# Two-layer network: convolution mixer, gated delta rule, squared-ReLU MLPs, final norm

A Trainium2 kernel in Tile, and a series of changes to it. Each change is traced through the code, then its result is given.

The kernel handles 1,024 tokens as two halves of 512 columns. TensorE multiplies by weight tiles that `weights` splits into a rounded part and a remainder, while VectorE, ScalarE and GpSimd run norms, convolution taps and gates. Generators in `behind` (norms, convolutions and two `delta` lanes) advance at each `tick()`, so their instructions interleave with the dense products, and the framework derives every wait from the recorded reads and writes. SBUF is divided among the pools `cp`, `wp`, `hp`, `ap`, `gp` and `sp`, entered in that order, and PSUM among `pm` with three banks and `pg` with five. The Trainium skill, in "SBUF — State Buffer", gives a trn2 partition 224 KiB less a 16 KiB descriptor scratch, which is 208 KiB or 212,992 bytes.

## The inputs

The reference program's inputs, by name, type and shape:

~~~text
x: float32 [1, 1024, 1024]
norm_mix_g: float32 [2, 1024]
norm_ffn_g: float32 [2, 1024]
final_norm_g: float32 [1024]
cv_w_pw1: float32 [1, 1024, 2048]
cv_b_pw1: float32 [1, 2048]
cv_w_dw: float32 [1, 31, 1024]
cv_b_dw: float32 [1, 1024]
cv_ln_g: float32 [1, 1024]
cv_ln_b: float32 [1, 1024]
cv_w_pw2: float32 [1, 1024, 1024]
cv_b_pw2: float32 [1, 1024]
gdn_w_in: float32 [1, 1024, 4112]
gdn_conv_w: float32 [1, 4, 3072]
gdn_a_log: float32 [1, 8]
gdn_dt_bias: float32 [1, 8]
gdn_norm_g: float32 [1, 128]
gdn_w_out: float32 [1, 1024, 1024]
mlp_w1: float32 [2, 1024, 4096]
mlp_w2: float32 [2, 4096, 1024]
~~~

## The kernel

This version passes the check below.

~~~python
from contextlib import ExitStack
import concourse.bass as bass
import concourse.tile as tile
from concourse import mybir
from concourse.masks import make_identity
F32 = mybir.dt.float32
F32R = mybir.dt.float32r
AF = mybir.ActivationFunctionType
ALU = mybir.AluOpType
PSUM = bass.MemoryType.PSUM
DRAM = bass.MemoryType.DRAM
P = 128
D = 1024
S = 1024
KC = D // P
HT = S // 2
NCH = HT // P
H = 8
NQ = 4
CW = 31
CP = CW - 1
EPS = 1e-6
HG = 2
CONV = ((("v", 1), ("a", 2), ("v", 1), ("a", 2), ("v", 1), ("a", 2), ("v", 1), ("s", 1)),
        (("v", 1), ("p", 1), ("v", 1), ("p", 1), ("v", 1), ("p", 1), ("v", 1), ("v", 1)))
SHARED = 19
INV = 6
IJ = 2
LANE = 40
WB = 2
AHEAD = 3
PRIO = 300
UY = 2
HB = 10
AB = 16
GB = 27
NB = 6
LNB = 1
def body(tc, a, out):
    with ExitStack() as ctx:
        _body(ctx, tc, a, out)
def _body(ctx, tc, a, out):
    nc = tc.nc
    cp = ctx.enter_context(tc.tile_pool(name="cp", bufs=1))
    wp = ctx.enter_context(tc.tile_pool(name="wp", bufs=2))
    hp = ctx.enter_context(tc.tile_pool(name="hp", bufs=HB))
    ap_ = ctx.enter_context(tc.tile_pool(name="ap", bufs=AB))
    gp = ctx.enter_context(tc.tile_pool(name="gp", bufs=GB))
    sp = ctx.enter_context(tc.tile_pool(name="sp", bufs=1))
    pm = ctx.enter_context(tc.tile_pool(name="pm", bufs=3, space=PSUM))
    pg = ctx.enter_context(tc.tile_pool(name="pg", bufs=5, space=PSUM))
    dp = ctx.enter_context(tc.tile_pool(name="dp", bufs=1, space=DRAM))
    def const(shape, name, val=None, dt=F32):
        t = cp.tile(shape, dt, tag=name, name=name)
        if val is not None:
            nc.gpsimd.memset(t, val)
        return t
    mean_w = const([P, P], "mean_w", 1.0 / D)
    ones = const([P, P], "ones", 1.0)
    eps = const([P, 1], "eps", EPS)
    ident = const([P, P], "ident")
    make_identity(nc, ident)
    triu = const([P, P], "triu")
    nc.gpsimd.affine_select(out=triu, in_=ones, pattern=[[1, P]], compare_op=ALU.is_ge,
                            fill=0.0, base=0, channel_multiplier=-1)
    tril = const([P, P], "tril")
    nc.gpsimd.affine_select(out=tril, in_=ones, pattern=[[-1, P]], compare_op=ALU.is_ge,
                            fill=0.0, base=-1, channel_multiplier=1)
    vec = const([P, a["vec"].shape[1]], "vec")
    nc.sync.dma_start(vec, a["vec"])
    col = {}
    n = 0
    for name, w in VEC:
        col[name] = vec[:, n:n + w]
        n += w
    def g_tile(name, shape=(P, HT), dt=F32):
        t = gp.tile([P, HT + 32], dt, tag="g", name=name)
        return t
    def split(dst, src):
        nc.scalar.activation(out=dst[:, 0, :], in_=src, func=AF.Copy)
        nc.vector.tensor_tensor(out=dst[:, 1, :], in0=src, in1=dst[:, 0, :].bitcast(F32),
                                op=ALU.subtract)
    def t_tile(name):
        return wp.tile([P, HT], F32, tag="t", name=name, bufs=3)
    def act_tile(name):
        return ap_.tile([P, 2, HT], F32R, tag="act", name=name)
    def weights(src, name, n=KC * P):
        if n < KC * P:
            raw = wp.tile([P, KC * P], F32, tag="raw", name=f"raw_{name}")
            nc.sync.dma_start(raw[:, :n], src)
            r3 = raw[:, :n].rearrange("p (k m) -> p k m", k=KC)
            both = wp.tile([P, KC * P], F32R, tag="wh", name=f"wh_{name}", bufs=WB)
            b4 = both.rearrange("p (k i m) -> p k i m", k=KC, i=2)
            nc.scalar.activation(out=b4[:, :, 0], in_=r3, func=AF.Copy)
            nc.vector.tensor_tensor(out=b4[:, :, 1], in0=r3, in1=b4[:, :, 0].bitcast(F32),
                                    op=ALU.subtract)
            return both, None
        raw = wp.tile([P, KC * P], F32, tag="raw", name=f"raw_{name}")[:, :n]
        nc.sync.dma_start(raw, src)
        wh = wp.tile([P, KC * P], F32R, tag="wh", name=f"wh_{name}", bufs=WB)[:, :n]
        wl = wp.tile([P, KC * P], F32R, tag="wl", name=f"wl_{name}", bufs=WB)[:, :n]
        nc.scalar.activation(out=wh, in_=raw, func=AF.Copy)
        nc.vector.tensor_tensor(out=wl, in0=raw, in1=wh.bitcast(F32), op=ALU.subtract)
        return wh, wl
    behind = []
    def tick():
        for g in list(behind):
            if next(g, "end") == "end":
                behind.remove(g)
    def start(g):
        behind.append(g)
        return g
    def finish(*gs):
        gs = list(gs)
        while gs:
            for g in list(gs):
                if next(g, "end") == "end":
                    gs.remove(g)
                    if g in behind:
                        behind.remove(g)
    def product(wh, wl, act, name, m=P, cols=slice(0, HT)):
        ps = pm.tile([P, HT], F32, tag="mm", name=f"ps_{name}")
        o = ps[:, cols]
        for k in range(KC):
            s = slice(k * P, (k + 1) * P)
            hi, lo = act[k][:, 0, cols], act[k][:, 1, cols]
            last = k == KC - 1
            if wl is None and not last:
                nc.tensor.matmul(o, wh[:, s], hi, start=(k == 0), stop=False)
                nc.tensor.matmul(o[:m], wh[:, k * P:k * P + m], lo, start=False, stop=False)
            elif wl is None:
                nc.tensor.matmul(o[:m], wh[:, k * P:k * P + m], lo, start=False, stop=False)
                nc.tensor.matmul(o, wh[:, s], hi, start=False, stop=True)
            else:
                nc.tensor.matmul(o, wh[:, s], hi, start=(k == 0), stop=False)
                nc.tensor.matmul(o, wh[:, s], lo, start=False, stop=False)
                nc.tensor.matmul(o, wl[:, s], hi, start=False, stop=last)
            if k == 3:
                tick()
        return ps
    plan = order(a)
    split_w = []
    def fetch():
        if plan:
            name, src = plan.pop(0)
            with tc.high_priority(PRIO):
                split_w.append((name, weights(src, name, src.shape[1])))
    def dense(act, name, m=P, cols=slice(0, HT)):
        while len(split_w) < AHEAD and plan:
            fetch()
        was, (wh, wl) = split_w.pop(0)
        assert was == name, (was, name)
        return product(wh, wl, act, name, m, cols)
    def mean(acc, name):
        ps = pg.tile([P, HT], F32, tag="pg", name=f"mean_{name}")
        nc.tensor.matmul(ps, mean_w, acc, start=True, stop=True)
        return ps
    def rstd(ms, name):
        r = g_tile(f"rstd_{name}")[:, :HT]
        nc.scalar.activation(out=r, in_=ms, func=AF.Sqrt, bias=eps[:, 0:1], scale=1.0)
        nc.vector.reciprocal(r, r)
        return r
    def squares(src, name):
        sq = g_tile(f"sq_{name}")[:, :HT]
        nc.scalar.activation(out=sq, in_=src, func=AF.Square)
        return sq
    def sumsq(get, name, acc, eng=nc.vector):
        for k in range(KC):
            sq = squares(get(k), f"{name}{k}")
            if k == 0:
                acc.append(sq)
            else:
                eng.tensor_tensor(out=acc[0], in0=acc[0], in1=sq, op=ALU.add)
            yield
    def norm(get, g, name, act, eng=nc.vector):
        acc = []
        yield from sumsq(get, name, acc, eng)
        ms = mean(acc[0], name)
        yield
        r = rstd(ms, name)
        for k in range(KC):
            y = g_tile(f"y_{name}{k}")[:, :HT]
            nc.vector.scalar_tensor_tensor(out=y, in0=get(k), scalar=g[:, k:k + 1], in1=r,
                                           op0=ALU.mult, op1=ALU.mult)
            act.append(act_tile(f"xn_{name}{k}"))
            split(act[k], y)
            yield
    def norm_later(get, g, name, act):
        for k in range(KC):
            act.append(act_tile(f"xn_{name}{k}"))
            nc.scalar.activation(out=act[k][:, 0, :], in_=get(k), func=AF.Copy, scale=g[:, k:k + 1])
            nc.vector.scalar_tensor_tensor(out=act[k][:, 1, :], in0=get(k), scalar=g[:, k:k + 1],
                                           in1=act[k][:, 0, :].bitcast(F32), op0=ALU.mult,
                                           op1=ALU.subtract)
        acc = None
        for k in range(KC):
            sq = squares(get(k), f"{name}{k}")
            if k == 0:
                acc = sq
            else:
                nc.gpsimd.tensor_tensor(out=acc, in0=acc, in1=sq, op=ALU.add)
        return acc
    hs = [[None] * KC, [None] * KC]
    spill = [None, None]
    def h_tile(name, tag="h"):
        if tag == "g":
            return g_tile(name)[:, :HT]
        return hp.tile([P, HT], F32, tag="h", name=name)
    def x_src(hf, k):
        return a["x"][k * P:(k + 1) * P, hf * HT:(hf + 1) * HT]
    def h_of(hf):
        return lambda k: hs[hf][k]
    def read(src, name):
        t = g_tile(name)[:, :HT]
        nc.sync.dma_start(t, src)
        return t
    def put_away(hf):
        spill[hf] = []
        for k in range(KC):
            s = dp.tile([P, HT], F32, tag=f"hs{hf}{k}", name=f"hs{hf}{k}")
            nc.sync.dma_start(s, hs[hf][k])
            spill[hf].append(s)
    def add_h(hf, o, ps):
        nc.vector.tensor_tensor(out=hs[hf][o], in0=hs[hf][o], in1=ps, op=ALU.add)
    us = [[None] * KC, [None] * KC]
    cs = [[None] * KC, [None] * KC]
    csum = [None, None]
    cparts = [[None] * KC, [None] * KC]
    def pw1(hf, act, cts, acc=None):
        r = None
        for ct in cts:
            pa = dense(act, f"pa{hf}_{ct}")
            if acc is not None and r is None:
                r = rstd(mean(acc, f"p1{hf}"), f"p1{hf}")
            if r is not None:
                xx = t_tile(f"xa{hf}_{ct}")
                nc.vector.tensor_tensor(out=xx, in0=pa, in1=r, op=ALU.mult)
                pa = xx
            tick()
            pb = dense(act, f"pb{hf}_{ct}")
            if r is not None:
                xx = t_tile(f"xb{hf}_{ct}")
                nc.vector.tensor_tensor(out=xx, in0=pb, in1=r, op=ALU.mult)
                pb = xx
            sg = t_tile(f"sg{hf}_{ct}")
            nc.scalar.activation(out=sg, in_=pb, func=AF.Sigmoid,
                                 bias=col["b_pw1"][:, KC + ct:KC + ct + 1])
            u = g_tile(f"u{hf}_{ct}")
            if hf == 0:
                nc.vector.memset(u[:, 0:CP], 0.0)
            else:
                nc.vector.tensor_copy(u[:, 0:CP], carry[:, ct, :])
            nc.vector.scalar_tensor_tensor(out=u[:, CP:CP + HT], in0=pa,
                                           scalar=col["b_pw1"][:, ct:ct + 1], in1=sg,
                                           op0=ALU.add, op1=ALU.mult)
            if hf == 0:
                nc.vector.tensor_copy(carry[:, ct, :], u[:, HT:HT + CP])
            us[hf][ct] = u
            tick()
    carry = sp.tile([P, KC, CP], F32, tag="carry", name="carry")
    def conv_of(hf, kinds):
        return [ct for ct in range(KC) if CONV[hf][ct][0] in kinds]
    def own_taps(hf, ct):
        return {"v": CW, "s": CW - SHARED}.get(CONV[hf][ct][0], 0)
    def tap(ct, j):
        return col["w_dw"][:, ct * CW + j:ct * CW + j + 1]
    def conv_done(hf, ct, c):
        cs[hf][ct] = c
        us[hf][ct] = None
        if csum[hf] is None:
            csum[hf] = c
            return
        s = csum[hf]
        if sum(x is not None for x in cs[hf]) == 2:
            s = g_tile(f"ln{hf}")[:, :HT]
        nc.vector.tensor_tensor(out=s, in0=csum[hf], in1=c, op=ALU.add)
        csum[hf] = s
    def conv_pool(hf):
        for ct in conv_of(hf, "aps"):
            while us[hf][ct] is None:
                yield
            u = us[hf][ct]
            how, pace = CONV[hf][ct]
            j0 = own_taps(hf, ct)
            c = g_tile(f"cp{hf}_{ct}")[:, :HT]
            nc.scalar.activation(out=c, in_=u[:, j0:j0 + HT], func=AF.Identity, scale=tap(ct, j0),
                                 bias=col["b_dw"][:, ct:ct + 1])
            for j in range(j0 + 1, CW):
                t = g_tile(f"cv{hf}_{ct}_{j}")[:, :HT]
                if how == "p":
                    nc.gpsimd.tensor_scalar(out=t, in0=u[:, j:j + HT], scalar1=tap(ct, j),
                                            scalar2=None, op0=ALU.mult)
                else:
                    nc.scalar.activation(out=t, in_=u[:, j:j + HT], func=AF.Copy,
                                         scale=tap(ct, j))
                nc.gpsimd.tensor_tensor(out=c, in0=c, in1=t, op=ALU.add)
                if j % pace == 0:
                    yield
            if j0:
                cparts[hf][ct] = c
            else:
                conv_done(hf, ct, c)
    def conv_vec(hf):
        for ct in conv_of(hf, "vs"):
            while us[hf][ct] is None:
                yield
            u = us[hf][ct]
            n = own_taps(hf, ct)
            acc = pg.tile([P, HT], F32, tag="pg", name=f"ca{hf}_{ct}")
            if n == CW:
                c = g_tile(f"c{hf}_{ct}")[:, :HT]
                nc.vector.tensor_scalar(out=acc, in0=u[:, 0:HT], scalar1=tap(ct, 0),
                                        scalar2=col["b_dw"][:, ct:ct + 1], op0=ALU.mult,
                                        op1=ALU.add)
            else:
                nc.vector.tensor_scalar(out=acc, in0=u[:, 0:HT], scalar1=tap(ct, 0), scalar2=None,
                                        op0=ALU.mult)
            for j in range(1, n):
                nc.vector.scalar_tensor_tensor(out=c if j == CW - 1 else acc, in0=u[:, j:j + HT],
                                               scalar=tap(ct, j), in1=acc, op0=ALU.mult,
                                               op1=ALU.add)
                if j % CONV[hf][ct][1] == 0:
                    yield
            if n < CW:
                while cparts[hf][ct] is None:
                    yield
                c = cparts[hf][ct]
                nc.vector.tensor_tensor(out=c, in0=c, in1=acc, op=ALU.add)
            conv_done(hf, ct, c)
    def layer_norm(hf, act):
        c = cs[hf]
        while any(x is None for x in c):
            yield
        mu = mean(csum[hf], f"lnm{hf}")
        yield
        v = pg.tile([P, HT], F32, tag="pg", name=f"lnv{hf}")
        for k in range(KC):
            nc.vector.tensor_tensor(out=c[k], in0=c[k], in1=mu, op=ALU.subtract)
            sq = squares(c[k], f"ln{hf}{k}")
            if hf and LNB:
                if k:
                    nc.gpsimd.tensor_tensor(out=sq, in0=sq, in1=sq0, op=ALU.add)
                sq0 = sq
                if k == KC - 1:
                    nc.tensor.matmul(v, mean_w, sq, start=True, stop=True)
            elif k % 2 == 0:
                sq0 = sq
            else:
                nc.vector.tensor_tensor(out=sq, in0=sq, in1=sq0, op=ALU.add)
                nc.tensor.matmul(v, mean_w, sq, start=(k == 1), stop=(k == KC - 1))
            yield
        yield
        r = rstd(v, f"ln{hf}")
        for k in range(KC):
            b, g = col["ln_b"][:, k:k + 1], col["ln_g"][:, k:k + 1]
            if k % 2:
                nc.gpsimd.tensor_tensor(out=c[k], in0=c[k], in1=r, op=ALU.mult)
            else:
                nc.vector.scalar_tensor_tensor(out=c[k], in0=c[k], scalar=g, in1=r, op0=ALU.mult,
                                               op1=ALU.mult)
                g = 1.0
            act.append(act_tile(f"la{hf}{k}"))
            nc.scalar.activation(out=act[k][:, 0, :], in_=c[k], func=AF.Silu, bias=b, scale=g)
            nc.scalar.activation(out=c[k], in_=c[k], func=AF.Silu, bias=b, scale=g)
            nc.vector.tensor_tensor(out=act[k][:, 1, :], in0=c[k],
                                    in1=act[k][:, 0, :].bitcast(F32), op=ALU.subtract)
            yield
    def pw2(hf, act):
        for o in range(KC):
            ps = dense(act, f"p2{hf}_{o}")
            x = hs[hf][o]
            if x is None:
                x = read(x_src(hf, o), f"x2{hf}{o}")
                hs[hf][o] = h_tile(f"h{hf}{o}")
            nc.vector.scalar_tensor_tensor(out=hs[hf][o], in0=ps, scalar=col["b_pw2"][:, o:o + 1],
                                           in1=x, op0=ALU.add, op1=ALU.add)
            tick()
    def mlp_hid(l, hf, act, q):
        hid = []
        for o in range(KC):
            ps = dense(act, f"m1_{l}{hf}_{q}{o}")
            t = t_tile(f"mt_{l}{hf}_{q}{o}")
            nc.scalar.activation(out=t, in_=ps, func=AF.Relu)
            nc.scalar.activation(out=t, in_=t, func=AF.Square)
            d = act_tile(f"hid_{l}{hf}_{q}{o}")
            split(d, t)
            hid.append(d)
            tick()
        return hid
    def mlp_out_last(l, hf, hid, q):
        fin = []
        for t in range(2):
            cols = slice(t * HT // 2, (t + 1) * HT // 2)
            for o in range(KC):
                ps = dense(hid, f"m2_{l}{hf}_{q}{o}", cols=cols)
                nc.vector.tensor_tensor(out=hs[hf][o][:, cols], in0=hs[hf][o][:, cols],
                                        in1=ps[:, cols], op=ALU.add)
                tick()
            fin.append(start(final(hf, cols)))
        finish(*fin)
    def mlp_out(l, hf, hid, q, r2=None, os=range(KC)):
        for o in os:
            ps = dense(hid, f"m2_{l}{hf}_{q}{o}")
            if r2 is not None:
                xx = t_tile(f"xo_{l}{hf}_{q}{o}")
                nc.vector.tensor_tensor(out=xx, in0=ps, in1=r2, op=ALU.mult)
                ps = xx
            add_h(hf, o, ps)
            tick()
    def mlp(l, hf, act, qs=range(NQ)):
        for q in qs:
            mlp_out(l, hf, mlp_hid(l, hf, act, q), q)
    CV = 3
    NT = 3 * H
    tails = sp.tile([P, NT, CV], F32, tag="tails", name="tails")
    state = [sp.tile([P, P], F32, tag=f"st{h}", name=f"st{h}") for h in range(H)]
    inverting = []
    cols = {}
    qkv = {}
    zz = {}
    def ab(hf, act):
        ps = dense(act, f"ab{hf}", 64)
        xl = g_tile(f"gq{hf}")[:64, :HT]
        nc.scalar.activation(out=xl, in_=ps[64:], func=AF.Copy)
        nc.vector.tensor_tensor(out=xl, in0=xl, in1=ps[:64], op=ALU.add)
        ps = xl
        gb = g_tile(f"gb{hf}")[:64, :HT]
        x = g_tile(f"gx{hf}")[:32, :HT]
        e = g_tile(f"ge{hf}")[:32, :HT]
        w = g_tile(f"gw{hf}")[:32, :HT]
        l = g_tile(f"gl{hf}")[:32, :HT]
        nc.vector.tensor_scalar(out=x, in0=ps[:32], scalar1=col["dt"][:32], scalar2=None,
                                op0=ALU.add)
        nc.vector.scalar_tensor_tensor(out=e, in0=x, scalar=-1.0, in1=x, op0=ALU.mult, op1=ALU.max)
        nc.scalar.activation(out=e, in_=e, func=AF.Exp, scale=-1.0)
        nc.vector.tensor_scalar(out=w, in0=e, scalar1=1.0, scalar2=None, op0=ALU.add)
        nc.scalar.activation(out=l, in_=w, func=AF.Ln)
        nc.vector.scalar_tensor_tensor(out=w, in0=w, scalar=-1.0, in1=e, op0=ALU.add,
                                       op1=ALU.subtract)
        nc.vector.tensor_tensor(out=l, in0=l, in1=w, op=ALU.subtract)
        nc.vector.scalar_tensor_tensor(out=l, in0=x, scalar=0.0, in1=l, op0=ALU.max, op1=ALU.add)
        na = sp.tile([32, 1], F32, tag=f"na{hf}", name=f"na{hf}")
        nc.scalar.activation(out=na, in_=col["alog"][:32], func=AF.Exp)
        nc.vector.tensor_scalar(out=gb[:32], in0=l, scalar1=na[:, 0:1], scalar2=-1.0,
                                op0=ALU.mult, op1=ALU.mult)
        nc.scalar.activation(out=gb[32:64], in_=ps[32:64], func=AF.Sigmoid)
        pt = pg.tile([P, NCH, 64], F32, tag="pg", name=f"abt{hf}")
        for c in range(NCH):
            nc.tensor.transpose(pt[:, c, :], gb[:, c * P:(c + 1) * P], ident[:64, :64])
        gbt = sp.tile([P, NCH, 64], F32, tag=f"gbt{hf}", name=f"gbt{hf}")
        nc.vector.tensor_copy(gbt, pt)
        pc = pg.tile([P, 2, NCH, H], F32, tag="pg", name=f"gcp{hf}")
        nc.tensor.matmul(pc[:, 0], triu, gbt[:, :, 0:H], start=True, stop=True)
        nc.tensor.matmul(pc[:, 1], ones, gbt[:, :, 0:H], start=True, stop=True)
        names = ["gc", "gl", "eg", "edl", "egl"]
        ct = sp.tile([P, len(names), H, NCH], F32, tag=f"cols{hf}", name=f"cols{hf}")
        cc = {nm: ct[:, i] for i, nm in enumerate(names)}
        nc.vector.tensor_copy(ct[:, 0:2].rearrange("p i h c -> p i c h"), pc)
        nc.vector.tensor_tensor(out=cc["edl"], in0=cc["gl"], in1=cc["gc"], op=ALU.subtract)
        nc.scalar.activation(out=cc["eg"], in_=cc["gc"], func=AF.Exp)
        nc.scalar.activation(out=cc["edl"], in_=cc["edl"], func=AF.Exp)
        nc.scalar.activation(out=cc["egl"], in_=cc["gl"], func=AF.Exp)
        cc["gbt"] = gbt
        pr = pg.tile([H * NCH, P], F32, tag="pg", name=f"gcr{hf}")
        nc.tensor.transpose(pr, ct[:, 0].rearrange("p h c -> p (h c)"), ident)
        gr = sp.tile([H * NCH, P], F32, tag=f"gcs{hf}", name=f"gcs{hf}")
        nc.vector.tensor_copy(gr, pr)
        cc["row"] = dp.tile([H, HT], F32, tag=f"gcd{hf}", name=f"gcd{hf}")
        nc.sync.dma_start(cc["row"].rearrange("h (c t) -> (h c) t", c=NCH), gr)
        cols[hf] = cc
    def gin(hf, act, h):
        for ty in range(4):
            ps = dense(act, f"in{hf}_{h}{ty}")
            y = g_tile(f"iy{hf}_{h}{ty}")[:, :HT]
            if ty < 3:
                t = ty * H + h
                r = g_tile(f"ir{hf}_{h}{ty}")
                if hf == 0:
                    nc.vector.memset(r[:, 0:CV], 0.0)
                else:
                    nc.vector.tensor_copy(r[:, 0:CV], tails[:, t, :])
                nc.scalar.activation(out=r[:, CV:CV + HT], in_=ps, func=AF.Copy)
                if hf == 0:
                    nc.vector.tensor_copy(tails[:, t, :], r[:, HT:HT + CV])
                def w(j):
                    return col["w_sc"][:, t * 4 + j:t * 4 + j + 1]
                nc.vector.tensor_scalar(out=y, in0=r[:, 0:HT], scalar1=w(0), scalar2=None,
                                        op0=ALU.mult)
                for j in range(1, 4):
                    nc.vector.scalar_tensor_tensor(out=y, in0=r[:, j:j + HT], scalar=w(j), in1=y,
                                                   op0=ALU.mult, op1=ALU.add)
                nc.scalar.activation(out=y, in_=y, func=AF.Silu)
            else:
                nc.scalar.activation(out=y, in_=ps, func=AF.Silu)
            s = dp.tile([P, HT], F32, tag=f"sc{hf}_{h}{ty}", name=f"sc{hf}_{h}{ty}")
            nc.sync.dma_start(s, y)
            qkv[hf, h, ty] = s
            tick()
    def bc(x, n=P):
        return x.unsqueeze(2).to_broadcast([P, x.shape[1], n])
    def load(hf, h, ty):
        t = g_tile(f"ld{hf}_{h}{ty}")[:, :HT]
        nc.sync.dma_start(t, qkv[hf, h, ty])
        return t
    def delta(hf, h0, yo):
        hh = range(h0, h0 + HG)
        cc = cols[hf]
        NU = HG * NCH
        nm = f"{hf}_{h0}"
        qT, kT, vT, kd, v1, X, AT = {}, {}, {}, {}, {}, {}, {}
        cl = sp.tile([P, 8, HG, NCH], F32, tag="cl", name=f"cl{nm}", bufs=2)
        ssk, ssq, rec, rk, sk2, nbe, sv, ro = [cl[:, i] for i in range(8)]
        beta = cc["gbt"][:, :, 32 + h0:32 + h0 + HG].rearrange("p c h -> p h c")
        eg = cc["eg"][:, h0:h0 + HG]
        def tok(src, name):
            ps = pg.tile([P, NCH, P], F32, tag="pg", name=f"tk{name}")
            for c in range(NCH):
                nc.tensor.transpose(ps[:, c, :], src[:, c * P:(c + 1) * P], ident)
            return ps
        def sums(ps, dst, name):
            sq = g_tile(f"sqs{name}")[:, :HT]
            nc.scalar.activation(out=sq, in_=ps.rearrange("p c d -> p (c d)"), func=AF.Square)
            nc.vector.tensor_reduce(out=dst, in_=sq.rearrange("p (c d) -> p c d", c=NCH),
                                    op=ALU.add, axis=mybir.AxisListType.X)
        for h in hh:
            kT[h] = load(hf, h, 1)
            qT[h] = load(hf, h, 0)
        yield
        yield
        for i, h in enumerate(hh):
            ps = tok(kT[h], f"k{nm}{h}")
            sums(ps, ssk[:, i], f"k{nm}{h}")
            kd[h] = g_tile(f"kd{nm}{h}")[:, :HT]
            nc.vector.tensor_tensor(out=kd[h].rearrange("p (c d) -> p c d", c=NCH), in0=ps,
                                    in1=bc(cc["edl"][:, h]), op=ALU.mult)
            yield
            sq = g_tile(f"sqq{nm}{h}")[:, :HT]
            nc.scalar.activation(out=sq, in_=qT[h], func=AF.Square)
            ps = pg.tile([P, NCH], F32, tag="pg", name=f"sq{nm}{h}")
            for c in range(NCH):
                nc.tensor.matmul(ps[:, c:c + 1], sq[:, c * P:(c + 1) * P], ones[:, 0:1],
                                 start=True, stop=True)
            nc.vector.tensor_copy(ssq[:, i], ps)
            yield
        nc.vector.tensor_scalar(out=rec, in0=ssk, scalar1=EPS, scalar2=None, op0=ALU.add)
        nc.vector.reciprocal(rec, rec)
        nc.scalar.activation(out=rk, in_=rec, func=AF.Sqrt)
        nc.vector.tensor_tensor(out=sk2, in0=rec, in1=beta, op=ALU.mult)
        nc.vector.tensor_tensor(out=sv, in0=rk, in1=beta, op=ALU.mult)
        nc.vector.scalar_tensor_tensor(out=nbe, in0=sk2, scalar=-1.0, in1=eg, op0=ALU.mult,
                                       op1=ALU.mult)
        xd = dp.tile([NU, 4, 32, 32], F32, tag=f"xd{nm}", name=f"xd{nm}")
        for i, h in enumerate(hh):
            gr = g_tile(f"gr{nm}{h}")[:, :HT]
            nc.sync.dma_start(gr, cc["row"][h].partition_broadcast(P))
            yield
            qe = g_tile(f"qe{nm}{h}")[:, :HT]
            nc.scalar.activation(out=qe, in_=gr, func=AF.Exp)
            e = g_tile(f"e{nm}{h}")[:, :HT]
            e3 = e.rearrange("p (c d) -> p c d", c=NCH)
            nc.vector.tensor_tensor(out=e3, in0=gr.rearrange("p (c d) -> p c d", c=NCH),
                                    in1=bc(cc["gc"][:, h]), op=ALU.subtract)
            nc.vector.scalar_tensor_tensor(out=e, in0=e, scalar=-1.0, in1=e, op0=ALU.mult,
                                           op1=ALU.max)
            nc.scalar.activation(out=e, in_=e, func=AF.Exp, scale=-1.0)
            el = g_tile(f"el{nm}{h}")[:, :HT]
            el3 = el.rearrange("p (c d) -> p c d", c=NCH)
            nc.gpsimd.tensor_tensor(out=el3, in0=e3,
                                    in1=tril.unsqueeze(1).to_broadcast([P, NCH, P]), op=ALU.mult)
            nc.gpsimd.tensor_tensor(out=e3, in0=e3,
                                    in1=triu.unsqueeze(1).to_broadcast([P, NCH, P]), op=ALU.mult)
            yield
            g1 = pg.tile([P, NCH, P], F32, tag="pg", name=f"g1{nm}{h}")
            for c in range(NCH):
                s = slice(c * P, (c + 1) * P)
                nc.tensor.matmul(g1[:, c, :], kT[h][:, s], kT[h][:, s], start=True, stop=True)
            X[h] = g_tile(f"X{nm}{h}")[:, :HT].rearrange("p (c d) -> p c d", c=NCH)
            for c in range(NCH):
                nc.vector.scalar_tensor_tensor(out=X[h][:, c, :], in0=g1[:, c, :],
                                               scalar=sk2[:, i, c:c + 1], in1=el3[:, c, :],
                                               op0=ALU.mult, op1=ALU.mult)
            for b in range(4):
                r = slice(32 * b, 32 * b + 32)
                nc.sync.dma_start(
                    xd[i * NCH:(i + 1) * NCH, b].rearrange("u i j -> i u j"), X[h][r, :, r])
            yield
            g2 = pg.tile([P, NCH, P], F32, tag="pg", name=f"g2{nm}{h}")
            for c in range(NCH):
                s = slice(c * P, (c + 1) * P)
                nc.tensor.matmul(g2[:, c, :], kT[h][:, s], qT[h][:, s], start=True, stop=True)
            nc.gpsimd.tensor_tensor(out=qT[h], in0=qe, in1=qT[h], op=ALU.mult)
            AT[h] = g_tile(f"AT{nm}{h}")[:, :HT]
            nc.vector.tensor_tensor(out=AT[h], in0=g2.rearrange("p c d -> p (c d)"), in1=e,
                                    op=ALU.mult)
            yield
        qe = qT
        while inverting:
            yield
        inverting.append(nm)
        fx = wp.tile([NU * 4, 32, 32], F32, tag="fx", name=f"fx{nm}", bufs=1)
        ft = wp.tile([NU * 4, 32, 32], F32, tag="ft", name=f"ft{nm}", bufs=1)
        nc.sync.dma_start(fx, xd.rearrange("u b i j -> (u b) i j"))
        nc.gpsimd.memset(ft, 0.0)
        nc.gpsimd.memset(ft.rearrange("p i j -> p (i j)")[:, 0:1024:33], 1.0)
        for j in range(31):
            sh = [NU * 4, 31 - j, j + 1]
            fm = wp.tile([NU * 4, 256], F32, tag="fm", name=f"fm{nm}{j}", bufs=2)
            fm = fm[:, :sh[1] * sh[2]].rearrange("p (i j) -> p i j", j=j + 1)
            nc.gpsimd.tensor_tensor(out=fm, in0=fx[:, j + 1:, j:j + 1].to_broadcast(sh),
                                    in1=ft[:, j:j + 1, 0:j + 1].to_broadcast(sh), op=ALU.mult)
            nc.gpsimd.tensor_tensor(out=ft[:, j + 1:, 0:j + 1], in0=ft[:, j + 1:, 0:j + 1],
                                    in1=fm, op=ALU.subtract)
            if j == 3:
                for h in hh:
                    vT[h] = load(hf, h, 2)
            if j % IJ == IJ - 1:
                yield
        inverting.remove(nm)
        td = dp.tile([NU, 4, 32, 32], F32, tag=f"td{nm}", name=f"td{nm}")
        nc.sync.dma_start(td.rearrange("u b i j -> (u b) i j"), ft)
        T = wp.tile([P, NU, 32], F32, tag="T", name=f"T{nm}", bufs=1)
        for b in range(4):
            nc.sync.dma_start(T[32 * b:32 * b + 32], td[:, b].rearrange("u i j -> i u j"))
        for i, h in enumerate(hh):
            ps = tok(vT[h], f"v{nm}{h}")
            v1[h] = g_tile(f"v1{nm}{h}")[:, :HT]
            nc.vector.tensor_tensor(out=v1[h].rearrange("p (c d) -> p c d", c=NCH), in0=ps,
                                    in1=bc(sv[:, i]), op=ALU.mult)
            yield
        for i in range(INV):
            yield
        ub = wp.tile([P, NU, 32], F32, tag="ub", name=f"ub{nm}", bufs=1)
        nc.vector.transpose(ub.rearrange("p u j -> p (u j)"), T.rearrange("p u j -> p (u j)"))
        U = {}
        for i, h in enumerate(hh):
            U[h] = g_tile(f"U{nm}{h}")[:, :HT].rearrange("p (c d) -> p c d", c=NCH)
            nc.gpsimd.memset(U[h], 0.0)
            for b in range(4):
                r = slice(32 * b, 32 * b + 32)
                nc.vector.tensor_copy(U[h][r, :, r], ub[r, i * NCH:(i + 1) * NCH, :])
        for i in range(UY):
            yield
        y1 = pg.tile([P, NU, 32], F32, tag="pg", name=f"y1{nm}")
        for i, h in enumerate(hh):
            for c in range(NCH):
                u = i * NCH + c
                for o in (0, 64):
                    nc.tensor.matmul(y1[o:o + 32, u, :], X[h][o:o + 64, c, o:o + 32],
                                     U[h][o:o + 64, c, o + 32:o + 64], start=True, stop=True)
        y1s = wp.tile([P, NU, 32], F32, tag="y1s", name=f"y1s{nm}", bufs=1)
        for o in (0, 64):
            nc.scalar.activation(out=y1s[o:o + 32], in_=y1[o:o + 32], func=AF.Copy)
        yield
        y2 = pg.tile([P, NU, 32], F32, tag="pg", name=f"y2{nm}")
        for u in range(NU):
            for o in (0, 64):
                nc.tensor.matmul(y2[o:o + 32, u, :], T[o:o + 32, u, :], y1s[o:o + 32, u, :],
                                 start=True, stop=True)
        ux = y1s[32:64]
        nc.scalar.activation(out=ux, in_=y2[:32], func=AF.Copy, scale=-1.0)
        for i, h in enumerate(hh):
            for o in (0, 64):
                nc.vector.tensor_scalar(out=U[h][o:o + 32, :, o + 32:o + 64],
                                        in0=y2[o:o + 32, i * NCH:(i + 1) * NCH, :], scalar1=-1.0,
                                        scalar2=None, op0=ALU.mult)
        yield
        t6s = wp.tile([64, NU, 64], F32, tag="t6s", name=f"t6s{nm}", bufs=1)
        nc.vector.transpose(t6s[32:, :, :32], ux)
        nc.gpsimd.memset(t6s[:32, :, 32:], 0.0)
        nc.gpsimd.tensor_copy(t6s[:32, :, :32], T[:32])
        nc.gpsimd.tensor_copy(t6s[32:, :, 32:], T[32:64])
        y3 = pg.tile([P, NU, 64], F32, tag="pg", name=f"y3{nm}")
        for i, h in enumerate(hh):
            for c in range(NCH):
                u = i * NCH + c
                nc.tensor.matmul(y3[:64, u, :], X[h][64:, c, 0:64], U[h][64:, c, 64:],
                                 start=True, stop=True)
        y3s = wp.tile([64, NU, 64], F32, tag="y3s", name=f"y3s{nm}", bufs=1)
        nc.vector.tensor_copy(y3s, y3[:64])
        yield
        y4 = pg.tile([P, NU, 64], F32, tag="pg", name=f"y4{nm}")
        for u in range(NU):
            nc.tensor.matmul(y4[:64, u, :], t6s[:, u, :], y3s[:, u, :], start=True, stop=True)
        for i, h in enumerate(hh):
            nc.scalar.activation(out=U[h][0:64, :, 64:], in_=y4[:64, i * NCH:(i + 1) * NCH, :],
                                 func=AF.Copy, scale=-1.0)
        po = {h: pg.tile([P, NCH, P], F32, tag="pg", name=f"po{nm}{h}") for h in hh}
        for c in range(NCH):
            s = slice(c * P, (c + 1) * P)
            first = hf == 0 and c == 0
            R, ys = {}, {}
            yield
            for i, h in enumerate(hh):
                if first:
                    R[h] = v1[h][:, s]
                else:
                    pk = pg.tile([P, P], F32, tag="pg", name=f"pk{nm}{h}{c}")
                    nc.tensor.matmul(pk, kT[h][:, s], state[h], start=True, stop=True)
                    R[h] = wp.tile([P, P], F32, tag="R", name=f"R{nm}{h}{c}", bufs=4)
                    nc.vector.scalar_tensor_tensor(out=R[h], in0=pk, scalar=nbe[:, i, c:c + 1],
                                                   in1=v1[h][:, s], op0=ALU.mult, op1=ALU.add)
            yield
            for i, h in enumerate(hh):
                py = pg.tile([P, P], F32, tag="pg", name=f"py{nm}{h}{c}")
                nc.tensor.matmul(py, U[h][:, c, :], R[h], start=True, stop=True)
                ys[h] = wp.tile([P, P], F32, tag="ys", name=f"ys{nm}{h}{c}", bufs=4)
                nc.scalar.activation(out=ys[h], in_=py, func=AF.Copy)
            yield
            for i, h in enumerate(hh):
                if not first:
                    nc.tensor.matmul(po[h][:, c, :], qe[h][:, s], state[h], start=True,
                                     stop=False)
                nc.tensor.matmul(po[h][:, c, :], AT[h][:, s], ys[h], start=first, stop=True)
                if not (hf == 1 and c == NCH - 1):
                    pS = pg.tile([P, P], F32, tag="pg", name=f"pS{nm}{h}{c}")
                    nc.tensor.matmul(pS, kd[h][:, s], ys[h], start=True, stop=True)
                    if first:
                        nc.vector.tensor_copy(state[h], pS)
                    else:
                        nc.vector.scalar_tensor_tensor(
                            out=state[h], in0=state[h], scalar=cc["egl"][:, h, c:c + 1], in1=pS,
                            op0=ALU.mult, op1=ALU.add)
        nc.vector.tensor_scalar(out=rec, in0=ssq, scalar1=float(P), scalar2=EPS * P, op0=ALU.mult,
                                op1=ALU.add)
        nc.vector.reciprocal(rec, rec)
        for i, h in enumerate(hh):
            sums(po[h], ro[:, i], f"o{nm}{h}")
        nc.vector.scalar_tensor_tensor(out=ro, in0=ro, scalar=1.0 / P, in1=rec, op0=ALU.mult,
                                       op1=ALU.mult)
        nc.vector.tensor_scalar(out=ro, in0=ro, scalar1=EPS, scalar2=None, op0=ALU.add)
        nc.vector.reciprocal(ro, ro)
        nc.vector.tensor_tensor(out=ro, in0=ro, in1=rec, op=ALU.mult)
        nc.scalar.activation(out=ro, in_=ro, func=AF.Sqrt)
        for i, h in enumerate(hh):
            on = g_tile(f"on{nm}{h}")[:, :HT]
            nc.vector.tensor_tensor(out=on.rearrange("p (c d) -> p c d", c=NCH), in0=po[h],
                                    in1=bc(ro[:, i]), op=ALU.mult)
            yield
            pt = tok(on, f"o{nm}{h}")
            z = load(hf, h, 3)
            nc.vector.scalar_tensor_tensor(out=z, in0=pt.rearrange("p c d -> p (c d)"),
                                           scalar=col["gng"][:, 0:1], in1=z, op0=ALU.mult,
                                           op1=ALU.mult)
            yo[h] = dp.tile([P, HT], F32, tag=f"yo{nm}{h}", name=f"yo{nm}{h}")
            nc.sync.dma_start(yo[h], z)
    def gact(hf, yo, act):
        for h in range(H):
            while yo[h] is None:
                yield
            y = read(yo[h], f"yi{hf}{h}")
            act.append(act_tile(f"oa{hf}{h}"))
            split(act[h], y)
            yield
    def gout(hf, act, tag="h"):
        for o in range(KC):
            ps = dense(act, f"go{hf}_{o}")
            x = read(spill[hf][o], f"hr{hf}{o}")
            hs[hf][o] = h_tile(f"hn{hf}{o}", tag)
            nc.vector.tensor_tensor(out=hs[hf][o], in0=x, in1=ps, op=ALU.add)
            tick()
    def final(hf, cols=slice(0, HT)):
        nm = f"f{hf}_{cols.start}"
        n = cols.stop - cols.start
        acc = None
        ms = pg.tile([P, HT], F32, tag="pg", name=f"mean_{nm}")[:, :n]
        for k in range(KC):
            sq = g_tile(f"sq_{nm}{k}")[:, :n]
            nc.scalar.activation(out=sq, in_=hs[hf][k][:, cols], func=AF.Square)
            if k == 0:
                acc = sq
            elif k < KC - 1:
                nc.vector.tensor_tensor(out=acc, in0=acc, in1=sq, op=ALU.add)
            yield
        nc.tensor.matmul(ms, mean_w, acc, start=True, stop=False)
        nc.tensor.matmul(ms, mean_w, sq, start=False, stop=True)
        yield
        r = g_tile(f"rstd_{nm}")[:, :n]
        nc.scalar.activation(out=r, in_=ms, func=AF.Sqrt, bias=eps[:, 0:1], scale=1.0)
        nc.vector.reciprocal(r, r)
        for k in range(KC):
            y = g_tile(f"fo{nm}{k}")[:, :n]
            nc.vector.scalar_tensor_tensor(out=y, in0=hs[hf][k][:, cols],
                                           scalar=col["g_fin"][:, k:k + 1], in1=r, op0=ALU.mult,
                                           op1=ALU.mult)
            c0 = hf * HT + cols.start
            nc.sync.dma_start(out[k * P:(k + 1) * P, c0:c0 + n], y)
            yield
    def g_of(name, i):
        return col[name][:, i * KC:(i + 1) * KC]
    def chain(*gs):
        for g in gs:
            yield from g
    def gdn_in(hf, act, deltas):
        ab(hf, act)
        for h in range(H):
            gin(hf, act, h)
            if h % HG == HG - 1:
                deltas.append(h + 1 - HG)
    def gdn(hf, ready, yo, lane):
        for h0 in range(lane * HG, H, 2 * HG):
            while h0 not in ready:
                yield
            yield from delta(hf, h0, yo)
    def later(g, n):
        for _ in range(n):
            yield
        yield from g
    fetch()
    for k in range(KC):
        hs[0][k] = h_tile(f"h0{k}")
        nc.sync.dma_start(hs[0][k], x_src(0, k))
    fetch()
    xa, xb, la = [], [], []
    acc = norm_later(h_of(0), g_of("g_mix", 0), "a0", xa)
    cv = start(conv_vec(0))
    cw = start(conv_pool(0))
    nb = start(norm(lambda k: read(x_src(1, k), f"xr{k}"), g_of("g_mix", 0), "b0", xb, nc.gpsimd))
    pw1(0, xa, range(KC), acc)
    finish(nb)
    pw1(1, xb, range(NB))
    finish(cv, cw)
    ln = start(layer_norm(0, la))
    pw1(1, xb, range(NB, KC))
    finish(ln)
    pw2(0, la)
    xa, lb = [], []
    acc = norm_later(h_of(0), g_of("g_ffn", 0), "a1", xa)
    cv = start(conv_vec(1))
    cw = start(conv_pool(1))
    ln = start(layer_norm(1, lb))
    for q in range(NQ):
        hid = mlp_hid(0, 0, xa, q)
        if q == 0:
            r2 = rstd(mean(acc, "r2"), "r2")
            nc.vector.tensor_tensor(out=r2, in0=r2, in1=r2, op=ALU.mult)
        mlp_out(0, 0, hid, q, r2)
    finish(cv, cw, ln)
    xa, xb = [], []
    na = start(norm(h_of(0), g_of("g_mix", 1), "a2", xa))
    pw2(1, lb)
    finish(na)
    put_away(0)
    nb = start(norm(h_of(1), g_of("g_ffn", 0), "b1", xb))
    ready, yo = [], [None] * H
    ln = [start(gdn(0, ready, yo, 0)), start(later(gdn(0, ready, yo, 1), LANE))]
    gdn_in(0, xa, ready)
    finish(nb)
    oa = []
    mlp(0, 1, xb, range(NQ - 1))
    hid = mlp_hid(0, 1, xb, NQ - 1)
    finish(*ln)
    ga = start(gact(0, yo, oa))
    mlp_out(0, 1, hid, NQ - 1)
    finish(ga)
    xb = []
    nb = start(norm(h_of(1), g_of("g_mix", 1), "b2", xb))
    gout(0, oa)
    finish(nb)
    put_away(1)
    xa = []
    na = start(norm(h_of(0), g_of("g_ffn", 1), "a3", xa))
    ready, yo = [], [None] * H
    ln = [start(gdn(1, ready, yo, 0)), start(later(gdn(1, ready, yo, 1), LANE))]
    gdn_in(1, xb, ready)
    finish(na)
    mlp(1, 0, xa, range(0, NQ - 1))
    hid = mlp_hid(1, 0, xa, NQ - 1)
    oa = []
    finish(*ln)
    ga = start(gact(1, yo, oa))
    mlp_out(1, 0, hid, NQ - 1, os=range(0, 2))
    finish(ga)
    gout(1, oa, "g")
    xb = []
    nb = start(norm(h_of(1), g_of("g_ffn", 1), "b3", xb))
    mlp_out(1, 0, hid, NQ - 1, os=range(2, KC))
    finish(nb)
    fa = start(final(0))
    mlp(1, 1, xb, range(0, NQ - 1))
    hid = mlp_hid(1, 1, xb, NQ - 1)
    finish(fa)
    mlp_out_last(1, 1, hid, NQ - 1)
def order(a):
    def pw1(hf):
        return [(f"p{'ab'[i]}{hf}_{ct}", a["w_pw1"][i * KC + ct])
                for ct in range(KC) for i in range(2)]
    def pw2(hf):
        return [(f"p2{hf}_{o}", a["w_pw2"][o]) for o in range(KC)]
    def m1(l, hf, q):
        return [(f"m1_{l}{hf}_{q}{o}", a["w1"][l, q * KC + o]) for o in range(KC)]
    def m2(l, hf, q):
        return [(f"m2_{l}{hf}_{q}{o}", a["w2"][l, q * KC + o]) for o in range(KC)]
    def mlp(l, hf):
        return [x for q in range(NQ) for x in m1(l, hf, q) + m2(l, hf, q)]
    def gin(hf):
        return [(f"ab{hf}", a["w_ab"])] + [(f"in{hf}_{h}{ty}", a["w_in"][ty * H + h])
                                           for h in range(H) for ty in range(4)]
    def gout(hf):
        return [(f"go{hf}_{o}", a["w_out"][o]) for o in range(KC)]
    m10 = mlp(1, 0)
    return (pw1(0) + pw1(1) + pw2(0) + mlp(0, 0) + pw2(1) + gin(0) + mlp(0, 1) + gout(0) + gin(1)
            + m10[:2 - KC] + gout(1) + m10[2 - KC:] + mlp(1, 1)
            + m2(1, 1, NQ - 1))
VEC = [("g_mix", 2 * KC), ("g_ffn", 2 * KC), ("g_fin", KC), ("b_pw1", 2 * KC), ("w_dw", KC * CW),
       ("b_dw", KC), ("ln_g", KC), ("ln_b", KC), ("b_pw2", KC), ("w_sc", 3 * H * 4), ("dt", 1),
       ("alog", 1), ("gng", 1)]
def arrange(i):
    import numpy as np
    def cols(x):
        return np.asarray(x).reshape(-1, P).T
    def pad(x):
        r = np.zeros((P, 1), np.float32)
        r[:len(x), 0] = x
        return r
    def tiles(w):
        w = np.asarray(w)
        k, n = w.shape
        t = w.reshape(k // D, KC, P, n // P, P).transpose(0, 3, 2, 1, 4)
        return np.ascontiguousarray(t).reshape(-1, P, D)
    w_in = np.asarray(i["gdn_w_in"])[0]
    nab = 4 * D
    wab = np.zeros((D, 64), np.float32)
    wab[:, 0:H] = w_in[:, nab:nab + H]
    wab[:, 32:32 + H] = w_in[:, nab + H:]
    v = {
        "g_mix": np.concatenate([cols(i["norm_mix_g"][l]) for l in range(2)], 1),
        "g_ffn": np.concatenate([cols(i["norm_ffn_g"][l]) for l in range(2)], 1),
        "g_fin": cols(i["final_norm_g"]),
        "b_pw1": cols(i["cv_b_pw1"][0]),
        "w_dw": np.asarray(i["cv_w_dw"])[0].T.reshape(KC, P, CW).transpose(1, 0, 2).reshape(P, -1),
        "b_dw": cols(i["cv_b_dw"][0]),
        "ln_g": cols(i["cv_ln_g"][0]),
        "ln_b": cols(i["cv_ln_b"][0]),
        "b_pw2": cols(i["cv_b_pw2"][0]),
        "w_sc": np.asarray(i["gdn_conv_w"])[0].T.reshape(3 * H, P, 4).transpose(1, 0, 2)
        .reshape(P, -1),
        "dt": pad(np.asarray(i["gdn_dt_bias"])[0]),
        "alog": pad(np.asarray(i["gdn_a_log"])[0]),
        "gng": pad(np.asarray(i["gdn_norm_g"])[0]),
    }
    r = {
        "x": np.asarray(i["x"])[0].T,
        "vec": np.concatenate([v[n] for n, _ in VEC], 1),
        "w_pw1": tiles(i["cv_w_pw1"][0]),
        "w_pw2": tiles(i["cv_w_pw2"][0]),
        "w_in": tiles(w_in[:, :nab]),
        "w_ab": wab.reshape(KC, P, 64).transpose(1, 0, 2).reshape(P, -1),
        "w_out": tiles(i["gdn_w_out"][0]),
        "w1": np.stack([tiles(np.asarray(i["mlp_w1"])[l]) for l in range(2)]),
        "w2": np.stack([tiles(np.asarray(i["mlp_w2"])[l]) for l in range(2)]),
    }
    return {k: np.ascontiguousarray(x) for k, x in r.items()}
def kernel(**inputs):
    import numpy as np
    import concourse.bacc as bacc
    from concourse.bass_utils import run_bass_kernel_spmd
    nc = bacc.Bacc("TRN2", target_bir_lowering=False, num_devices=1)
    arrays = arrange(inputs)
    aps = {k: nc.dram_tensor(k, v.shape, mybir.dt.from_np(v.dtype), kind="ExternalInput").ap()
           for k, v in arrays.items()}
    out = nc.dram_tensor("out", (D, S), F32, kind="ExternalOutput").ap()
    with tile.TileContext(nc, schedule_with_timeline_sim=True, auto_bufs=True) as tc:
        body(tc, aps, out)
    r = run_bass_kernel_spmd(nc, [arrays], core_ids=[0])
    return np.ascontiguousarray(r.results[0]["out"].T).reshape(1, S, D)
~~~

## The check

Each version is built for the chip and then run in the instruction-level simulator with its race detector on. The run must end, and the outputs must be finite and agree with the reference within bounds. A version can fail by a data race (a PSUM bank conflict among them), a semaphore race, a deadlock, NaN or inf, wrong values, a read of memory that it has not written, or a refusal by the build. The simulator fills memory that was never written with NaN and refuses most reads of bytes that still belong to an earlier tile. Tile gives a tile its slot at its first write; tiles of one tag take their slots in the order in which the code first writes them, while other ready work may be reordered; a deadlock over slots is found when the kernel is built.

## Change 1, to the kernel above

~~~diff
--- before.py
+++ after.py
@@ -24,13 +24,10 @@
 CONV = ((("v", 1), ("a", 2), ("v", 1), ("a", 2), ("v", 1), ("a", 2), ("v", 1), ("s", 1)),
         (("v", 1), ("p", 1), ("v", 1), ("p", 1), ("v", 1), ("p", 1), ("v", 1), ("v", 1)))
 SHARED = 19
-INV = 6
+INV = 4
 IJ = 2
 LANE = 40
-WB = 2
-AHEAD = 3
-PRIO = 300
-UY = 2
+WB = 3
 HB = 10
 AB = 16
 GB = 27
@@ -143,10 +140,9 @@
     def fetch():
         if plan:
             name, src = plan.pop(0)
-            with tc.high_priority(PRIO):
-                split_w.append((name, weights(src, name, src.shape[1])))
+            split_w.append((name, weights(src, name, src.shape[1])))
     def dense(act, name, m=P, cols=slice(0, HT)):
-        while len(split_w) < AHEAD and plan:
+        while len(split_w) < 2 and plan:
             fetch()
         was, (wh, wl) = split_w.pop(0)
         assert was == name, (was, name)
@@ -638,8 +634,7 @@
             for b in range(4):
                 r = slice(32 * b, 32 * b + 32)
                 nc.vector.tensor_copy(U[h][r, :, r], ub[r, i * NCH:(i + 1) * NCH, :])
-        for i in range(UY):
-            yield
+        yield
         y1 = pg.tile([P, NU, 32], F32, tag="pg", name=f"y1{nm}")
         for i, h in enumerate(hh):
             for c in range(NCH):
@@ -959,7 +954,7 @@
     aps = {k: nc.dram_tensor(k, v.shape, mybir.dt.from_np(v.dtype), kind="ExternalInput").ap()
            for k, v in arrays.items()}
     out = nc.dram_tensor("out", (D, S), F32, kind="ExternalOutput").ap()
-    with tile.TileContext(nc, schedule_with_timeline_sim=True, auto_bufs=True) as tc:
+    with tile.TileContext(nc, schedule_with_timeline_sim=True) as tc:
         body(tc, aps, out)
     r = run_bass_kernel_spmd(nc, [arrays], core_ids=[0])
     return np.ascontiguousarray(r.results[0]["out"].T).reshape(1, S, D)
~~~

The change gives `wh` and `wl` three slots, queues two weights before each product at ordinary priority instead of three at raised priority, removes yields in `delta` through `INV` and `UY`, and drops `auto_bufs=True`. Two things are to be checked: whether every pool at its declared count fits together in an SBUF partition, and whether the tiles in `split_w` and `delta` always obtain slots in code order.

Each `wp` tag reserves its slots on all 128 partitions. `raw` has two slots of 4,096 bytes, and with `WB = 3` the tags `wh` and `wl` have three each, 32,768 bytes together. `t`, `fx`, `ft`, `fm`, `T`, `ub`, `y1s`, `t6s`, `y3s`, `R` and `ys` add 27,648. `cp` takes 4,352, `hp` 10 × 2,048, `ap` 16 × 4,096 and `gp` 27 × 2,176.

These five pools reach 209,536 bytes. By the Trainium skill's "SBUF — State Buffer" a partition offers 212,992, so at most 3,456 remain for `sp`, the last SBUF pool entered. `sp` needs 10,272: `carry` 960, `tails` 288, eight states 4,096, and 4,928 for `gbt`, `cols`, `gcs`, `cl` and `na`. It cannot be placed.

The slot order holds: `while len(split_w) < 2 and plan:` keeps one weight in use and one ahead, two of three slots, and the removed yields reorder nothing within a lane. The build stops at the allocation of `sp`.

Verdict: the build refuses it.

Result: the version was refused by the build.

~~~text
ValueError: Not enough space for pool "sp" with 10.03125 kb per partition, max_allocated=0 in MemoryType.SB. There was 3.21875 kb per partition left
  Pool allocated at kernel.py:46
  line 958, in kernel: body(tc, aps, out)
  line 37, in body: with ExitStack() as ctx:
~~~

## Change 2, to the kernel above

~~~diff
--- before.py
+++ after.py
@@ -24,13 +24,9 @@
 CONV = ((("v", 1), ("a", 2), ("v", 1), ("a", 2), ("v", 1), ("a", 2), ("v", 1), ("s", 1)),
         (("v", 1), ("p", 1), ("v", 1), ("p", 1), ("v", 1), ("p", 1), ("v", 1), ("v", 1)))
 SHARED = 19
-INV = 6
+INV = 4
 IJ = 2
 LANE = 40
-WB = 2
-AHEAD = 3
-PRIO = 300
-UY = 2
 HB = 10
 AB = 16
 GB = 27
@@ -89,7 +85,7 @@
             raw = wp.tile([P, KC * P], F32, tag="raw", name=f"raw_{name}")
             nc.sync.dma_start(raw[:, :n], src)
             r3 = raw[:, :n].rearrange("p (k m) -> p k m", k=KC)
-            both = wp.tile([P, KC * P], F32R, tag="wh", name=f"wh_{name}", bufs=WB)
+            both = wp.tile([P, KC * P], F32R, tag="wh", name=f"wh_{name}")
             b4 = both.rearrange("p (k i m) -> p k i m", k=KC, i=2)
             nc.scalar.activation(out=b4[:, :, 0], in_=r3, func=AF.Copy)
             nc.vector.tensor_tensor(out=b4[:, :, 1], in0=r3, in1=b4[:, :, 0].bitcast(F32),
@@ -97,8 +93,8 @@
             return both, None
         raw = wp.tile([P, KC * P], F32, tag="raw", name=f"raw_{name}")[:, :n]
         nc.sync.dma_start(raw, src)
-        wh = wp.tile([P, KC * P], F32R, tag="wh", name=f"wh_{name}", bufs=WB)[:, :n]
-        wl = wp.tile([P, KC * P], F32R, tag="wl", name=f"wl_{name}", bufs=WB)[:, :n]
+        wh = wp.tile([P, KC * P], F32R, tag="wh", name=f"wh_{name}")[:, :n]
+        wl = wp.tile([P, KC * P], F32R, tag="wl", name=f"wl_{name}")[:, :n]
         nc.scalar.activation(out=wh, in_=raw, func=AF.Copy)
         nc.vector.tensor_tensor(out=wl, in0=raw, in1=wh.bitcast(F32), op=ALU.subtract)
         return wh, wl
@@ -143,10 +139,9 @@
     def fetch():
         if plan:
             name, src = plan.pop(0)
-            with tc.high_priority(PRIO):
-                split_w.append((name, weights(src, name, src.shape[1])))
+            split_w.append((name, weights(src, name, src.shape[1])))
     def dense(act, name, m=P, cols=slice(0, HT)):
-        while len(split_w) < AHEAD and plan:
+        while len(split_w) < 2 and plan:
             fetch()
         was, (wh, wl) = split_w.pop(0)
         assert was == name, (was, name)
@@ -638,8 +633,7 @@
             for b in range(4):
                 r = slice(32 * b, 32 * b + 32)
                 nc.vector.tensor_copy(U[h][r, :, r], ub[r, i * NCH:(i + 1) * NCH, :])
-        for i in range(UY):
-            yield
+        yield
         y1 = pg.tile([P, NU, 32], F32, tag="pg", name=f"y1{nm}")
         for i, h in enumerate(hh):
             for c in range(NCH):
@@ -665,10 +659,12 @@
                                         scalar2=None, op0=ALU.mult)
         yield
         t6s = wp.tile([64, NU, 64], F32, tag="t6s", name=f"t6s{nm}", bufs=1)
-        nc.vector.transpose(t6s[32:, :, :32], ux)
+        tx = wp.tile([32, NU, 32], F32, tag="tx", name=f"tx{nm}", bufs=1)
+        nc.vector.transpose(tx.rearrange("p u j -> p (u j)"), ux.rearrange("p u j -> p (u j)"))
         nc.gpsimd.memset(t6s[:32, :, 32:], 0.0)
         nc.gpsimd.tensor_copy(t6s[:32, :, :32], T[:32])
         nc.gpsimd.tensor_copy(t6s[32:, :, 32:], T[32:64])
+        nc.scalar.activation(out=t6s[32:, :, :32], in_=tx, func=AF.Copy)
         y3 = pg.tile([P, NU, 64], F32, tag="pg", name=f"y3{nm}")
         for i, h in enumerate(hh):
             for c in range(NCH):
@@ -959,7 +955,7 @@
     aps = {k: nc.dram_tensor(k, v.shape, mybir.dt.from_np(v.dtype), kind="ExternalInput").ap()
            for k, v in arrays.items()}
     out = nc.dram_tensor("out", (D, S), F32, kind="ExternalOutput").ap()
-    with tile.TileContext(nc, schedule_with_timeline_sim=True, auto_bufs=True) as tc:
+    with tile.TileContext(nc, schedule_with_timeline_sim=True) as tc:
         body(tc, aps, out)
     r = run_bass_kernel_spmd(nc, [arrays], core_ids=[0])
     return np.ascontiguousarray(r.results[0]["out"].T).reshape(1, S, D)
~~~

The change drops `auto_bufs`, queues two weights before each product at ordinary priority, shortens the waits in `delta`, and transposes `ux` into a new tile `tx` that ScalarE copies into `t6s`. Two things are to be checked: whether `t6s[32:, :, :32]` receives each unit's transposed `ux` block before the `y4` matmuls, and whether all pools, `tx` included, fit in an SBUF partition at their declared counts.

ScalarE writes `ux = y1s[32:64]` as minus `y2[:32]`. The `y1s` copies fill only partitions 0–31 and 64–95, so these rows have no other writer. The VectorE transpose sees both operands as 32 × 256 and works in 32 × 32 blocks, so block `u` of `tx` is block `u` of `ux` transposed. `nc.scalar.activation(out=t6s[32:, :, :32], in_=tx, func=AF.Copy)` stores it beside the zeros, `T[:32]` and `T[32:64]`. All four quadrants of each unit are written, and the tracked dependency on `t6s` holds the `y4` matmuls behind those writes.

`tx` takes 8 × 32 × 4 = 1,024 bytes on every partition, so `wp` grows from 52,224 to 53,248. With `cp` 4,352, `hp` 20,480, `ap` 65,536, `gp` 58,752 and `sp` 10,272 the sum is 212,640 bytes of about 208 KiB, and everything is placed.

`wh` and `wl` keep two slots through `bufs=2`. One weight is in use and one ahead, so each new first write waits only on instructions earlier in the code.

Verdict: it passes the check.

Result: the version passed the check.

## Change 3, to the kernel above

~~~diff
--- before.py
+++ after.py
@@ -664,18 +664,17 @@
                                         in0=y2[o:o + 32, i * NCH:(i + 1) * NCH, :], scalar1=-1.0,
                                         scalar2=None, op0=ALU.mult)
         yield
-        t6s = wp.tile([64, NU, 64], F32, tag="t6s", name=f"t6s{nm}", bufs=1)
-        nc.vector.transpose(t6s[32:, :, :32], ux)
-        nc.gpsimd.memset(t6s[:32, :, 32:], 0.0)
-        nc.gpsimd.tensor_copy(t6s[:32, :, :32], T[:32])
-        nc.gpsimd.tensor_copy(t6s[32:, :, 32:], T[32:64])
+        t6 = pg.tile([P, NU, 64], F32, tag="pg", name=f"t6{nm}")
         y3 = pg.tile([P, NU, 64], F32, tag="pg", name=f"y3{nm}")
         for i, h in enumerate(hh):
             for c in range(NCH):
                 u = i * NCH + c
+                nc.tensor.transpose(t6[:64, u, :], U[h][0:64, c, 0:64], ident[:64, :64])
                 nc.tensor.matmul(y3[:64, u, :], X[h][64:, c, 0:64], U[h][64:, c, 64:],
                                  start=True, stop=True)
+        t6s = wp.tile([64, NU, 64], F32, tag="t6s", name=f"t6s{nm}", bufs=1)
         y3s = wp.tile([64, NU, 64], F32, tag="y3s", name=f"y3s{nm}", bufs=1)
+        nc.scalar.activation(out=t6s, in_=t6[:64], func=AF.Copy)
         nc.vector.tensor_copy(y3s, y3[:64])
         yield
         y4 = pg.tile([P, NU, 64], F32, tag="pg", name=f"y4{nm}")
~~~

The change builds `t6s` by TensorE transposes of each `U[h][0:64, c, 0:64]` into a PSUM tile `t6` and one ScalarE copy, replacing the VectorE transpose and GpSimd writes. Two things are to be checked: whether the five `pg` slots serve `t6` and `y3` alongside the other lane's tiles, and whether each transposed block of `U` is complete, zeros included, when it is read.

`t6` and `y3` are each 8 × 64 × 4 = 2,048 bytes per partition, one bank apiece. ScalarE's copy into `t6s` releases `t6` and VectorE's copy into `y3s` releases `y3`, both before the next `yield`, and neither copy needs another `pg` tile. Across yields the other lane keeps at most its two `po` tiles, and a running `norm` keeps one `ms`. That makes 2 + 1 + 2 = 5 against five slots. The Trainium skill's "PSUM — Partial Sum Buffer" forbids different row tiles in one bank together; the transposes read rows 0–63 and the `y3` matmuls rows 64–127, but into separate banks.

GpSimd's memset zeroes all of `U[h]`. VectorE then copies the diagonal blocks from `ub` and writes minus `y2` into rows 0–31, columns 32–63. Rows 32–63, columns 0–31 keep their zeros. These lines precede `nc.tensor.transpose(t6[:64, u, :], U[h][0:64, c, 0:64], ident[:64, :64])`, so the tracked dependency delivers a complete block. Later `y4` results go to columns 64 onward, outside it.

Verdict: it passes the check.

Result: the version passed the check.

## Change 4, on top of change 2

~~~diff
--- before.py
+++ after.py
@@ -650,7 +650,7 @@
             for o in (0, 64):
                 nc.tensor.matmul(y2[o:o + 32, u, :], T[o:o + 32, u, :], y1s[o:o + 32, u, :],
                                  start=True, stop=True)
-        ux = y1s[32:64]
+        ux = wp.tile([32, NU, 32], F32, tag="ux", name=f"ux{nm}", bufs=1)
         nc.scalar.activation(out=ux, in_=y2[:32], func=AF.Copy, scale=-1.0)
         for i, h in enumerate(hh):
             for o in (0, 64):
@@ -664,7 +664,6 @@
         nc.gpsimd.memset(t6s[:32, :, 32:], 0.0)
         nc.gpsimd.tensor_copy(t6s[:32, :, :32], T[:32])
         nc.gpsimd.tensor_copy(t6s[32:, :, 32:], T[32:64])
-        nc.scalar.activation(out=t6s[32:, :, :32], in_=tx, func=AF.Copy)
         y3 = pg.tile([P, NU, 64], F32, tag="pg", name=f"y3{nm}")
         for i, h in enumerate(hh):
             for c in range(NCH):
~~~

The change gives `ux` its own tile in place of `y1s[32:64]` and removes the ScalarE copy from `tx` into `t6s`. Two things are to be checked: whether the pools with the added `ux` tile fit in an SBUF partition, and whether every element of `t6s` that the `y4` matmuls read is written with the intended block of the transposed `U`.

`ux` and `tx` are both [32, NU, 32] F32 tiles with one slot. With `NU` = 8 each takes 1,024 bytes, and a tile on 32 partitions still reserves them on all 128. `wp` therefore holds the version it starts from, 53,248 bytes, plus 1,024, which is 54,272. `cp` takes 4,352, `hp` 20,480, `ap` 65,536 and `gp` 58,752, so the five pools reach 203,392. Of 212,992 bytes at most 9,600 remain, and `sp`, entered next, needs 10,272. It is at least 672 bytes short, and the build refuses the kernel.

`t6s` has a second fault. Its writers are now the memset of `t6s[:32, :, 32:]` and the two copies from `T`. Nothing writes `t6s[32:, :, :32]`, because the transpose ends in `tx`, which no line reads. The `y4` matmuls take `t6s[:, u, :]` whole, so they would read 32 × 32 unwritten elements per unit, NaN in the simulator. Placement belongs to the build, ahead of any simulated instruction, so the shortage is met first.

Verdict: the build refuses it.

Result: the version was refused by the build.

~~~text
ValueError: Not enough space for pool "sp" with 10.03125 kb per partition, max_allocated=0 in MemoryType.SB. There was 9.21875 kb per partition left
  Pool allocated at kernel.py:45
  line 958, in kernel: body(tc, aps, out)
  line 36, in body: with ExitStack() as ctx:
~~~

## Change 5, on top of change 2

~~~diff
--- before.py
+++ after.py
@@ -650,7 +650,7 @@
             for o in (0, 64):
                 nc.tensor.matmul(y2[o:o + 32, u, :], T[o:o + 32, u, :], y1s[o:o + 32, u, :],
                                  start=True, stop=True)
-        ux = y1s[32:64]
+        ux = wp.tile([32, NU, 32], F32, tag="ux", name=f"ux{nm}", bufs=1)
         nc.scalar.activation(out=ux, in_=y2[:32], func=AF.Copy, scale=-1.0)
         for i, h in enumerate(hh):
             for o in (0, 64):
~~~

The change gives `ux` its own 32-partition tile with one slot in `wp`, in place of the view `y1s[32:64]`. Two things are to be checked: whether the negated `y2[:32]` still reaches `t6s[32:, :, :32]` through `ux` and `tx` for every unit, and whether the pools with the added `ux` tile fit together in an SBUF partition.

ScalarE writes minus `y2[:32]` into all of `ux`, a [32, 8, 32] tile. The VectorE transpose reads it as 32 × 256 and turns each 32 × 32 block into the same block of `tx`, and `nc.scalar.activation(out=t6s[32:, :, :32], in_=tx, func=AF.Copy)` carries it on. Every unit reaches its quadrant ahead of `y4`. The single `ux` slot frees at the transpose, which needs no later `ux`, so the data path holds.

The view `y1s[32:64]` used bytes that `y1s` already owned, while the new tag needs 8 × 32 × 4 = 1,024 bytes, reserved on all 128 partitions despite the 32 rows. `wp` had 53,248 with `tx` and now has 54,272. Adding `cp` 4,352, `hp` 10 × 2,048, `ap` 16 × 4,096 and `gp` 27 × 2,176 gives 203,392 of 212,992 bytes.

`sp` comes last with 10,272: `carry`, `tails`, eight states and the `gbt`, `cols`, `gcs`, `cl` and `na` tiles. At most 9,600 remain, at least 672 too few, so the build cannot place `sp`.

Verdict: the build refuses it.

Result: the version was refused by the build.

~~~text
ValueError: Not enough space for pool "sp" with 10.03125 kb per partition, max_allocated=0 in MemoryType.SB. There was 9.21875 kb per partition left
  Pool allocated at kernel.py:45
  line 959, in kernel: body(tc, aps, out)
  line 36, in body: with ExitStack() as ctx:
~~~
